# Two-stage network block: attention, experts, convolution, Fourier mixing and MLP

A Trainium2 kernel in raw Bass, and a series of changes to it. Each change is traced through the code, then its result is given.

Each engine has a `Lane` whose semaphore rises by one per marked instruction, and `wait` emits a wait only for a value the lane has not yet seen. Most products with split weight blocks run on TensorE as three bf16 products of high and low parts, gathered in PSUM banks that are reused only after their `bank_free` signal. `WeightStream` brings weight blocks by DMA into two staging slots, and ScalarE and GpSimd split those not marked raw into three slots of high and low parts. `rms` squares on ScalarE, sums on TensorE and scales on VectorE, through the four slots of `self.value` or straight into `fp32_out`. The first stage ends with 32 expert groups summed into `acc`; `second` runs the Fourier, convolution, neighbourhood and MLP parts, with `fence` between the larger phases.

## The inputs

The reference program's inputs, by name, type and shape:

~~~text
x: float32 [1, 512, 1024]
meta_tokens: float32 [16, 1024]
ln1_w: float32 [1, 1024]
w_in: float32 [1, 1024, 3104]
da_lambda_q1: float32 [1, 64]
da_lambda_k1: float32 [1, 64]
da_lambda_q2: float32 [1, 64]
da_lambda_k2: float32 [1, 64]
da_subln_w: float32 [1, 128]
gla_gate_w2_f: float32 [1, 16, 256]
gla_gate_b_f: float32 [1, 256]
gla_gate_w2_b: float32 [1, 16, 256]
gla_gate_b_b: float32 [1, 256]
gla_norm_w: float32 [1, 128]
w_out: float32 [1, 1024, 1024]
ln2_w: float32 [1, 1024]
peer_w_q: float32 [1, 1024, 2048]
peer_sub_keys: float32 [1, 8, 2, 128, 128]
peer_u: float32 [1, 16384, 1024]
peer_v: float32 [1, 16384, 1024]
final_norm_w: float32 [1024]
c_2: float32 [1, 1024]
ctx_2: float32 [1, 256, 1024]
c_ctx_2: float32 [1024]
ada_w_2: float32 [1, 1024, 6144]
ada_b_2: float32 [1, 6144]
norm1_g_2: float32 [1, 1024]
norm2_g_2: float32 [1, 1024]
w_in_2: float32 [1, 1024, 2304]
w_fourier_2: float32 [1, 256, 256]
conv_dw_w_2: float32 [1, 31, 256]
conv_dw_b_2: float32 [1, 256]
conv_norm_g_2: float32 [1, 256]
conv_norm_b_2: float32 [1, 256]
conv_pw_w_2: float32 [1, 256, 256]
conv_pw_b_2: float32 [1, 256]
na_rpb_2: float32 [1, 8, 15, 31]
w_out_2: float32 [1, 1024, 1024]
mlp_w1_2: float32 [1, 1024, 4096]
mlp_w2_2: float32 [1, 4096, 1024]
final_norm_g_2: float32 [1024]
~~~

## The kernel

This version passes the check below. Parts that the changes do not touch are left out, as marked.

~~~python
import math
from contextlib import ExitStack
import numpy as np
import concourse.bass as bass
import concourse.mybir as mybir
F32 = mybir.dt.float32
BF16 = mybir.dt.bfloat16
U32 = mybir.dt.uint32
ALU = mybir.AluOpType
ACT = mybir.ActivationFunctionType
AX = mybir.AxisListType
P = 128
D = 1024
KT = D // P
BANK = 512
SEQ, META = 512, 16
T = SEQ + META
HT = T // 2
DA_HEADS, DA_DIM, ROPE = 4, 64, 16
LAM_INIT = 0.8 - 0.6 * math.exp(0.0)
GLA_HEADS, GLA_RANK, GLA_TAU = 4, 16, 16.0
JT = 66
NJ = T // JT
LEAF = JT // 2
EPS, LN_EPS = 1e-6, 1e-5
PH, NK, TOPK = 8, 128, 16
PICKS = PH * TOPK
EG = 4
TC = 32
AHEAD = 18
GROUPS = [AHEAD] + list(range(AHEAD)) + list(range(AHEAD + 1, NK // EG))
OC = 16
CTX = 256
NH2, HD2 = 8, 64
GW, ROWS, WC, WR = 64, 8, 16, 8
NBIAS = 2 * ROWS - 2
TAPS = 31
FFT_CH, FFT_G = 256, 4
KEYS2 = SEQ + CTX
class Lane:
    def __init__(self, nc, engine, name):
        self.engine, self.sem = engine, nc.alloc_semaphore(name)
        self.count, self.seen = 0, {}
    def wait(self, *signals):
        for s in signals:
            if s is None:
                continue
            if isinstance(s, list):
                self.wait(*s)
                continue
            sem, value = s
            if self.seen.get(id(sem), 0) < value:
                self.engine.wait_ge(sem, value)
                self.seen[id(sem)] = value
    def mark(self, instruction):
        instruction.then_inc(self.sem, 1)
        self.count += 1
        return (self.sem, self.count)
    @property
    def now(self):
        return (self.sem, self.count) if self.count else None
class Core:
    def __init__(self, nc):
# ... lines 64 to 67 left out
        self.pool = Lane(nc, nc.gpsimd, "pool_steps")
        self.sp = Lane(nc, nc.sync, "sp_steps")
        self.psum = nc.alloc_psum_tensor("psum", [P, 8, BANK], F32)
        self.bank_free = [None] * 8
        self.dma_sems = {}
    def bank(self, i, n=BANK, m=P):
        return self.psum[0:m, i, 0:n]
    def dma(self, lane, name, out, in_, after=()):
        lane.wait(*after)
        if name not in self.dma_sems:
            self.dma_sems[name] = [self.nc.alloc_semaphore(name), 0]
        entry = self.dma_sems[name]
        lane.engine.dma_start(out, in_).then_inc(entry[0], 16)
        entry[1] += 16
        return (entry[0], entry[1])
    def fence(self):
        signals = [x.now for x in (self.pe, self.act, self.dve, self.pool)]
        for lane in (self.pe, self.act, self.dve, self.pool):
            lane.wait(*signals)
class Memory:
    def __init__(self, nc):
        self.nc, self.stack = nc, ExitStack()
    def __call__(self, name, shape, dtype=F32):
        return self.stack.enter_context(self.nc.sbuf_tensor(name, shape, dtype))
    def close(self):
        self.stack.close()
class WeightStream:
    STAGES, SPLITS = 2, 3
    SIZE = 4096
    def __init__(self, core, plan):
        nc = core.nc
        self.core, self.plan = core, plan
        self.stage = nc.alloc_sbuf_tensor("weight_stage", [P, self.STAGES, self.SIZE], F32)
        self.high = nc.alloc_sbuf_tensor("weight_high", [P, self.SPLITS, self.SIZE], BF16)
        self.low = nc.alloc_sbuf_tensor("weight_low", [P, self.SPLITS, self.SIZE], BF16)
        self.stage_free, self.used = {}, {}
        self.loaded, self.split_done = [], {}
        self.n_split = self.n_next = 0
        self.pump()
        self.split()
    def view(self, buf, slot, n):
        rows, cols = self.plan[n][1].shape[1], self.plan[n][1].shape[2]
        return buf[:, slot, 0:rows * cols].rearrange("p (r c) -> p r c", c=cols)
    def pump(self):
        while len(self.loaded) < len(self.plan):
            n = len(self.loaded)
            if n >= self.STAGES and n - self.STAGES not in self.stage_free:
                return
            slot = n % self.STAGES
            free = self.stage_free.get(n - self.STAGES, [])
            self.loaded.append(self.core.dma(self.core.sp, f"weights_in_{slot}",
                                             self.view(self.stage, slot, n), self.plan[n][1], free))
    def split(self):
        n = self.n_split
        self.n_split += 1
        if n >= len(self.plan) or self.plan[n][2]:
            return
        c, slot = self.core, n % self.SPLITS
        stage = self.view(self.stage, n % self.STAGES, n)
        high, low = self.view(self.high, slot, n), self.view(self.low, slot, n)
        free = self.used.get(n - self.SPLITS)
        c.act.wait(self.loaded[n], free)
        h = c.act.mark(c.nc.scalar.activation(high, stage, ACT.Copy))
        c.pool.wait(self.loaded[n], free, h)
        lo = c.pool.mark(c.nc.gpsimd.tensor_tensor(low, stage, high, ALU.subtract))
        self.stage_free[n] = [h, lo]
        self.split_done[n] = lo
        self.pump()
    def next(self, name):
        n = self.n_next
        assert self.plan[n][0] == name, (self.plan[n][0], name)
        self.n_next += 1
        self.split()
        if self.plan[n][2]:
            return self.view(self.stage, n % self.STAGES, n), None, self.loaded[n]
        return (self.view(self.high, n % self.SPLITS, n), self.view(self.low, n % self.SPLITS, n),
                self.split_done[n])
    def release(self, signal):
        n = self.n_next - 1
        self.used[n] = signal
        if self.plan[n][2]:
            self.stage_free[n] = [signal]
            self.pump()
def three_products(core, out, left, right, first, last):
    pairs = ((0, 0), (0, 1), (1, 0))
    for i, (a, b) in enumerate(pairs):
        ins = core.nc.tensor.matmul(out, left[a], right[b], start=first and i == 0,
                                    stop=last and i == len(pairs) - 1)
    return ins
def split_value(core, value, high, low, after):
    core.act.wait(*after)
    h = core.act.mark(core.nc.scalar.activation(high, value, ACT.Copy))
    core.dve.wait(h, *after)
    return core.dve.mark(core.nc.vector.tensor_tensor(low, value, high, ALU.subtract))
class Net:
    def __init__(self, nc, d, out, gate_dram, act_dram):
        self.nc, self.d, self.out, self.gate_dram, self.act_dram = nc, d, out, gate_dram, act_dram
        self.c = Core(nc)
        self.ring = 0
    def take(self, banks=(0, 1, 2, 3, 4, 5, 6, 7)):
        i = banks[self.ring % len(banks)]
        self.ring += 1
        self.c.pe.wait(self.c.bank_free[i])
        return i
    def take_pair(self, n=4):
        j = 2 * (self.ring % n)
        self.ring += 1
        self.c.pe.wait(self.c.bank_free[j], self.c.bank_free[j + 1])
        return j
    def free(self, i, signal):
        self.c.bank_free[i] = signal
    def pair(self, j, m=P, n=HT):
        return self.c.psum[0:m, j:j + 2, 0:n]
    def load(self, name, out, in_, after=()):
        return self.c.dma(self.c.pool, name, out, in_, after)
    def const(self, mem, name, shape):
        t = mem(name, shape)
        full = t[tuple(slice(0, n) for n in shape)]
        return t, self.load(f"in_{name}", full, self.d[name])
# ... lines 187 to 194 left out
    def inverse_root(self, dst, banks, n, scale, eps, after):
        c = self.c
        c.act.wait(*after)
        s = c.act.mark(c.nc.scalar.activation(dst, banks, ACT.Sqrt, bias=eps, scale=scale))
        c.dve.wait(s)
        return s, c.dve.mark(c.nc.vector.reciprocal(dst, dst))
    def norm_buffers(self, mem, tag, n):
        self.square = mem(f"{tag}_square", [P, 4, n])
        self.inverse = mem(f"{tag}_inverse", [P, n])
        self.value = mem(f"{tag}_value", [P, 4, n])
        self.square_free = [None] * 4
    def rms(self, x, n, gain, after, store, shift=None, fp32_out=None):
        c, nc = self.c, self.nc
        ranges = [(0, n)] if n <= BANK else [(0, HT), (HT, n)]
        sq, inv, val = self.square, self.inverse, self.value
        banks = [self.take() for _ in ranges]
        parts_free = c.pe.now
        for t in range(KT):
            c.act.wait(after[t % len(after)], self.square_free[t % 4])
            s = c.act.mark(nc.scalar.activation(sq[:, t % 4, 0:n], x[:, t, 0:n], ACT.Square))
            c.pe.wait(s)
            for b, (lo, hi) in zip(banks, ranges):
                ins = nc.tensor.matmul(c.bank(b, hi - lo), self.ones[:, :], sq[:, t % 4, lo:hi],
                                       start=t == 0, stop=t == KT - 1, skip_group_check=True)
            self.square_free[t % 4] = c.pe.mark(ins)
        for b, (lo, hi) in zip(banks, ranges):
            s, last = self.inverse_root(inv[:, lo:hi], c.bank(b, hi - lo), n, 1.0 / D,
                                        self.eps[:, 0:1], [c.pe.now, c.dve.now])
            self.free(b, s)
        done, scaled = [None] * KT, {}
        c.act.wait(parts_free)
        c.dve.wait(parts_free, last)
        for t in range(KT + 2):
            if t < KT:
                v = fp32_out[:, t, 0:n] if fp32_out is not None else val[:, t % 4, 0:n]
                c.dve.wait(done[t - 4] if t >= 4 else last)
                s = c.dve.mark(nc.vector.scalar_tensor_tensor(v, x[:, t, 0:n], gain(t), inv[:, 0:n],
                                                              ALU.mult, ALU.mult))
                if store is None:
                    done[t] = s
                    continue
                c.act.wait(s)
                h = c.act.mark(nc.scalar.activation(store[0][:, t, 0:n], v, ACT.Identity, scale=1.0,
                                                    bias=shift(t) if shift else 0.0))
                scaled[t] = (v, h)
            if store is not None and t >= 2:
                u = t - 2
                v, h = scaled[u]
                c.dve.wait(h)
                if shift is None:
                    ins = nc.vector.tensor_tensor(store[1][:, u, 0:n], v, store[0][:, u, 0:n], ALU.subtract)
                else:
                    ins = nc.vector.scalar_tensor_tensor(store[1][:, u, 0:n], v, shift(u),
                                                         store[0][:, u, 0:n], ALU.add, ALU.subtract)
                done[u] = c.dve.mark(ins)
        return done
# ... lines 251 to 260 left out
    def token_product(self, out, block, cols, parts, tokens):
        high, low, _ = block
        for k in range(KT):
            ins = three_products(self.c, out, (parts[0][:, k, tokens], parts[1][:, k, tokens]),
                                 (high[:, k, cols], low[:, k, cols]), k == 0, k == KT - 1)
        return ins
# ... lines 267 to 273 left out
    def build(self):
# ... lines 275 to 277 left out
        def weights(name, src, raw=False):
            plan.append((name, src, raw))
# ... lines 280 to 290 left out
        def up(g):
            weights("u", d["peer_u"][g].rearrange("p (t e) -> p t e", t=KT))
# ... lines 293 to 316 left out
        ready = [c.pool.now, self.load("in_identity", self.ident[:, :], d["identity"]),
                 self.load("in_columns", self.cols[:, :], d["columns"])]
        self.mod = sb("modulation", [P, 6 * KT, 2], F32)
        self.gain1 = sb("gain1", [P, KT, 2], F32)
        self.gain2 = sb("gain2", [P, KT], F32)
        self.cond = sb("condition", [P, KT, 2], F32)
# ... lines 323 to 332 left out
        self.second()
    def col(self, name, t=0):
        at = COLUMNS[name] + t
        return self.cols[:, at:at + 1]
    def mixer(self):
        c, nc, d = self.c, self.nc, self.d
        parts = (self.x_high, self.x_low)
        outer = Memory(nc)
        z = outer("z", [2 * GLA_RANK, T])
        gqk = outer("gla_qk", [P, 4, T])
        gv = outer("gla_v", [JT, NJ, 512])
        gr = self.h[:, 0:4, :]
        da = Memory(nc)
        dq = da("da_q", [P, 4, SEQ])
        dk = da("da_k", [P, 4, T])
        dv = da("da_v", [P, 5, 512])
        first = Memory(nc)
        self.norm_buffers(first, "norm1", T)
        h0 = first("tokens_in", [P, KT, T])
        landed = [self.load(f"in_tokens_{g}", h0[:, 2 * g:2 * g + 2, :], d["tokens"][:, 2 * g:2 * g + 2, :])
                  for g in range(4)]
        landed = [landed[t // 2] for t in range(KT)]
        xn = self.rms(h0, T, lambda t: self.col("ln1", t), landed, parts)
        cos, sin, swap = self.square[:, 0, :], self.square[:, 1, :], self.square[:, 2, 0:P]
        summed = list(self.square_free)
        self.rope = (cos, sin, swap, self.square[:, 3, :],
                     [self.load(f"in_{name}", dst, d[name], summed)
                      for name, dst in (("rope_cos", cos), ("rope_sin", sin), ("rope_swap", swap))])
        def keep(lane, dst, scale=1.0):
            def evacuate(psum, done):
                lane.wait(done)
                if lane is c.act:
                    return lane.mark(nc.scalar.activation(dst, psum, ACT.Identity, scale=scale))
                return lane.mark(nc.vector.tensor_scalar(dst, psum, scale, None, ALU.mult))
            return evacuate
        def full_columns(name, dst, n_tiles, m, scales):
            block = self.w.next(name)
            for f in range(n_tiles):
                for g in range(2):
                    tokens = slice(HT * g, HT * (g + 1))
                    lane = c.act if (f + g) % 2 else c.dve
                    done = self.linear(block, slice(P * f, P * f + m), parts, tokens, HT, m, xn,
                                       keep(lane, dst(f)[:, tokens], scales[f]))
            self.w.release(done)
        def seq_columns(name, dst):
            block = self.w.next(name)
            for f in range(4):
                lane = c.act if f % 2 else c.dve
                done = self.linear(block, slice(P * f, P * (f + 1)), parts, slice(META, T), SEQ, P,
                                   xn, keep(lane, dst[:, f, :]))
            self.w.release(done)
        def rows(name, dst, step, between=None):
            block = self.w.next(name)
            for j in range(-(-T // step)):
# ... lines 387 to 391 left out
                done = c.pe.mark(self.token_product(c.bank(i, 512, m), block, slice(0, 512), parts,
                                                    slice(step * j, step * j + m)))
                self.free(i, keep(c.act if j % 2 else c.dve, dst[0:m, j, :])(c.bank(i, 512, m), done))
            self.w.release(done)
        full_columns("z", lambda f: z, 1, 2 * GLA_RANK, [1.0])
        full_columns("gla_qk", lambda f: gqk[:, f, :], 4, P, [0.125, 0.125, 1.0, 1.0])
        rows("gla_v", gv, JT)
        seq_columns("gla_r", gr)
        seq_columns("da_q", dq)
        full_columns("da_k", lambda f: dk[:, f, :], 4, P, [1.0] * 4)
        self.rotate(dq, META)
        rows("da_v", dv, P, lambda: self.rotate(dk, 0))
        mixed_free = c.pe.now
        projected = [c.act.now, c.dve.now]
        c.fence()
        first.close()
        self.attention(dq, dk, dv, projected)
        da.close()
        self.linear_attention(z, gqk, gv, gr, projected, mixed_free)
        c.fence()
        late = Memory(nc)
        landed = self.load("in_residual", self.h[:, :, :], d["tokens"][:, :, META:T])
        mixed = c.dve.now
        self.added = []
        for g in range(2):
            block = self.w.next("w_out")
            for f in range(4):
                t = 4 * g + f
                def add(psum, done, t=t):
                    c.dve.wait(done, landed)
                    self.added.append(c.dve.mark(nc.vector.tensor_tensor(
                        self.h[:, t, :], psum, self.h[:, t, :], ALU.add)))
                    return self.added[-1]
# ... lines 425 to 454 left out
    def advance(self):
        if self.norming is not None:
            try:
                next(self.norming)
            except StopIteration:
                self.norming = None
    def start_norms(self):
        self.norming = self.head_normed = self.head_summed = self.head_read = None
    def finish_norm(self):
        while self.norming is not None:
            self.advance()
# ... lines 466 to 475 left out
    def modulation_block(self, banks):
# ... lines 477 to 508 left out
        self.w.release(summed)
        c.act.wait(summed, self.mod_turned if g else None)
        copied = c.act.mark(nc.scalar.activation(self.mod_rows[0:4, :], c.bank(i, BANK, 4), ACT.Copy))
        self.free(i, copied)
# ... lines 513 to 525 left out
    def linear_attention(self, z, gqk, gv, gr, projected, mixed_free):
# ... lines 527 to 577 left out
        def scale(unit):
# ... lines 579 to 586 left out
            rv = run.rearrange("p (b n) -> p b n", n=n)
            c.pool.wait(step_free.get(slot))
            x = c.pool.mark(nc.gpsimd.tensor_tensor(
                exponent.rearrange("p (b n) -> p b n", n=n), rv,
# ... lines 591 to 636 left out
        def scores(n):
# ... lines 638 to 650 left out
            lane = c.dve if mask is not None or x % 2 == 0 else c.act
            lane.wait(done, weight_free.get(n - 3))
            if mask is not None:
                for half in range(2):
# ... lines 655 to 727 left out
    def attention(self, dq, dk, dv, projected):
# ... lines 729 to 758 left out
        def scores(n):
            h, qt = steps[n]
            v = n % 2
            for m in range(2):
# ... lines 763 to 769 left out
                st = stat[:, v, :]
                c.dve.wait(done, mixed_at.get(n - 2))
                s = c.dve.mark(nc.vector.tensor_reduce(st[:, m:m + 1], self.pair(j), AX.XY, ALU.max))
                c.dve.wait(s)
                s = c.dve.mark(nc.vector.tensor_scalar(st[:, 2 + m:3 + m], st[:, m:m + 1], -scale, None, ALU.mult))
                c.act.wait(s, mixed_at.get(n - 2))
                s = c.act.mark(nc.scalar.activation(
                    e[:, v, m, :].rearrange("p (b n) -> p b n", n=HT), self.pair(j), ACT.Exp,
# ... lines 778 to 781 left out
        def mixing(n):
            v = n % 2
            st = stat[:, v, :]
            c.dve.wait(exped_at[n], turned_at.get(n - 2))
            s = c.dve.mark(nc.vector.reciprocal(st[:, 6:8], st[:, 4:6]))
            c.dve.wait(s)
# ... lines 788 to 792 left out
        def turning(n):
# ... lines 794 to 799 left out
            turned_at[n] = c.pe.mark(ins)
            c.act.wait(turned_at[n], applied_at.get(n - 2))
            s = c.act.mark(nc.scalar.activation(mix_t[:, v, 0:4, :].rearrange("p a b -> p (a b)"),
                                                c.bank(4), ACT.Copy))
# ... lines 804 to 843 left out
    def experts(self):
# ... lines 845 to 862 left out
        hid_low = mem("hidden_low", [P, 2, EG, SEQ], BF16)
        n_groups = NK // EG
        loaded, gated, hidden, hidden_free = {}, {}, {}, {}
        def load_group(n):
            g = GROUPS[n]
            signals = [c.dma(c.sp, f"gates_in_{n % 2}", gates[:, n % 2, :, :, :],
                             self.gate_dram[:, :, EG * g:EG * (g + 1), :].rearrange("c p b n -> p c b n"),
                             [self.gates_written, gated.get(n - 2)])]
            if g < AHEAD:
                signals.append(c.dma(c.sp, f"act_in_{n % 2}", act[:, n % 2, :, :],
                                     self.act_dram[EG * g:EG * (g + 1)].rearrange("b p n -> p b n"),
                                     [self.spilled[EG * g:EG * (g + 1)]]))
            loaded[n] = signals
        def gate_tile(n, b, after):
# ... lines 877 to 880 left out
            w = c.dve.mark(nc.vector.tensor_tensor(v, v, gates[:, slot, :, b, :], ALU.mult))
            gated[n] = hidden[n] = split_value(c, a, hid_high[:, slot, b, :], hid_low[:, slot, b, :],
                                               [w, hidden_free.get(n - 2)])
        def hidden_group(n):
            if GROUPS[n] < AHEAD:
                for b in range(EG):
                    gate_tile(n, b, None)
                return
            block = self.w.next("u")
            for b in range(EG):
                def evacuate(psum, done, b=b):
                    c.act.wait(done, gated.get(n - 2))
                    s = c.act.mark(nc.scalar.activation(act[:, n % 2, b, :], psum, ACT.Gelu))
                    computed.append((b, s))
                    return s
                computed = []
                done = self.linear(block, slice(P * b, P * (b + 1)), parts, slice(0, SEQ), SEQ, P,
                                   xn, evacuate)
                if n > 0:
                    gate_tile(n, *computed[0])
                else:
                    first_tiles.extend(computed)
            self.w.release(done)
            for b, s in first_tiles:
                gate_tile(n, b, s)
            first_tiles.clear()
        first_tiles = []
        def down(n):
            block = self.w.next("v")
            c.pe.wait(block[2], hidden[n])
            for t in range(KT):
                i = self.take()
                for b in range(EG):
                    ins = three_products(c, c.bank(i), (block[0][:, b, P * t:P * (t + 1)],
                                                        block[1][:, b, P * t:P * (t + 1)]),
                                         (hid_high[:, n % 2, b, :], hid_low[:, n % 2, b, :]),
                                         b == 0, b == EG - 1)
                done = c.pe.mark(ins)
                c.dve.wait(done)
                if n == 0:
                    s = c.dve.mark(nc.vector.tensor_copy(acc[:, t, :], c.bank(i)))
                else:
                    c.dve.wait(self.acc_at[t])
                    s = c.dve.mark(nc.vector.tensor_tensor(acc[:, t, :], c.bank(i), acc[:, t, :], ALU.add))
                self.acc_at[t] = s
                self.free(i, s)
            hidden_free[n] = done
            self.w.release(done)
        self.acc_at = [None] * KT
        load_group(0)
        load_group(1)
        hidden_group(0)
        for n in range(n_groups):
            if n + 1 < n_groups:
                hidden_group(n + 1)
            if n + 2 < n_groups:
                load_group(n + 2)
            down(n)
        self.added = []
        for t in range(KT):
            c.dve.wait(self.acc_at[t])
            self.added.append(c.dve.mark(nc.vector.tensor_tensor(self.h[:, t, :], self.h[:, t, :], acc[:, t, :],
                                                                 ALU.add)))
        c.fence()
        mem.close()
    def fill(self, n):
        c, nc = self.c, self.nc
        for tile in range(self.n_spilled, min(self.n_spilled + n, AHEAD * EG)):
            b, slot = tile % EG, tile % 4
            if b == 0:
                self.fill_block = self.w.next("u")
            def evacuate(psum, done):
                c.act.wait(done, self.spilled[tile - 4] if tile >= 4 else None)
                s = c.act.mark(nc.scalar.activation(self.spill[:, slot, :], psum, ACT.Gelu))
                self.spilled.append(c.dma(c.sp, f"act_out_{slot}", self.act_dram[tile],
                                          self.spill[:, slot, :], [s]))
                return s
            done = self.linear(self.fill_block, slice(P * b, P * (b + 1)), (self.x_high, self.x_low),
                               slice(0, SEQ), SEQ, P, self.xn, evacuate)
            if b == EG - 1:
                self.w.release(done)
            self.n_spilled += 1
    def route(self, parts, xn):
# ... lines 964 to 978 left out
                def keep(psum, done, hp=hp):
                    c.act.wait(done, query_free[hp % 2])
                    got[0] = c.act.mark(nc.scalar.activation(query[:, hp % 2, :], psum, ACT.Copy))
                    return got[0]
# ... lines 983 to 1009 left out
        LOW = -3.0e38
# ... lines 1011 to 1097 left out
        for n in range(SEQ // OC):
            v = n % 2
            tok = slice(OC * n, OC * (n + 1))
            def spread(x):
                return pick_b[:, x, tok].unsqueeze(1).to_broadcast([P, NK, OC])
            c.dve.wait(hot_free.get(n - 2))
            c.dve.mark(nc.vector.tensor_tensor(left[:, v, :, :], iota[:, :, :], spread(0), ALU.is_equal))
            s = c.dve.mark(nc.vector.tensor_tensor(right[:, v, :, :], iota[:, :, :], spread(1), ALU.is_equal))
# ... lines 1106 to 1110 left out
            for q in range(OC // 4):
# ... lines 1112 to 1119 left out
                lane = c.act
                lane.wait(done, mats_out.get(chunk - 2))
                dst = mats[:, chunk % 2, :, at:at + 4].rearrange("p b x -> p x b")
                src = c.bank(i).rearrange("p (x b) -> p x b", b=NK)
# ... lines 1124 to 1128 left out
            if half == TC // OC - 1:
                mats_out[chunk] = c.dma(c.sp, f"gates_out_{chunk % 2}", self.gate_dram[chunk],
                                        mats[:, chunk % 2, :, :], [s])
        self.gates_written = [mats_out[chunk], mats_out[chunk - 1]]
        c.fence()
        for lane in (c.pe, c.act, c.dve, c.pool):
            lane.wait(*self.gates_written)
# ... lines 1136 to 1138 left out
    def second(self):
        c, nc, d = self.c, self.nc, self.d
        parts = (self.x_high, self.x_low)
        outer = Memory(nc)
        self.norm_buffers(outer, "norm_2", SEQ)
        residual = self.rms(self.h, SEQ, lambda t: self.col("final1", t), self.added, None,
                            fp32_out=self.h)
        mod, gain1, gain2 = self.mod, self.gain1, self.gain2
        ctx_high = outer("ctx_high", [P, KT, CTX], BF16)
        ctx_low = outer("ctx_low", [P, KT, CTX], BF16)
        heads = Memory(nc)
        kt = heads("na_k", [P, 4, KEYS2])
        vt = heads("na_v", [P, KEYS2 // P, 512])
        qt = heads("na_q", [P, 4, SEQ])
        ctx = qt[:, :, :].rearrange("p f (a n) -> p (f a) n", n=CTX)
        landed = self.load("in_ctx", ctx, d["ctx"])
        c.act.wait(self.modulated)
        xn = self.rms(self.h, SEQ, lambda t: gain1[:, t, 0:1], residual, parts,
                      shift=lambda t: mod[:, t, 0:1])
        ctx_n = self.rms(ctx, CTX, lambda t: gain1[:, t, 1:2], [landed],
                         (ctx_high, ctx_low), shift=lambda t: mod[:, t, 1:2])
        fin = heads("fourier_x", [P, 2, SEQ])
        conv = heads("conv_padded", [P, 2, SEQ + 2 * (TAPS // 2)])
        gin = heads("conv_gate", [P, 2, SEQ])
        wf, wf_in = self.const(heads, "w_fourier", [P, 2, FFT_CH])
        pw, pw_in = self.const(heads, "conv_pw_w", [P, 2, 256])
        dft = Memory(nc)
        chan = self.mod_rows[:, 0:2 * P].rearrange("p (a b) -> p a b", a=2)
        chan_in = self.load("in_dft_channels", chan, d["dft_channels"])
        tok, tok_in = self.const(dft, "dft_tokens", [P, 2, 4, SEQ])
        transformed = self.value[:, 0:2, :]
        def keep(dst, func=ACT.Copy):
            def evacuate(psum, done):
                c.act.wait(done)
                return c.act.mark(nc.scalar.activation(dst, psum, func))
            return evacuate
        def columns(name, dsts):
            block = self.w.next(name)
            for f, dst in enumerate(dsts):
                done = self.linear(block, slice(P * f, P * (f + 1)), parts, slice(0, SEQ), SEQ, P, xn, keep(*dst))
            self.w.release(done)
        half = TAPS // 2
        zeroed = c.dve.mark(nc.vector.memset(conv[:, :, :], 0.0))
        c.act.wait(zeroed)
        columns("conv_in", [(conv[:, g, half:half + SEQ],) for g in range(2)]
                + [(gin[:, g, :], ACT.Sigmoid) for g in range(2)])
        taps = self.convolution(conv, gin)
        next(taps)
        columns("fourier_in", [(fin[:, f, :],) for f in range(2)])
        c.pe.wait(c.act.now, chan_in, tok_in)
        self.fourier(fin, chan, tok, vt[:, 0:4, :], transformed)
        block = self.w.next("k2")
        for f in range(4):
            cols = slice(P * f, P * (f + 1))
            self.linear(block, cols, parts, slice(0, SEQ), SEQ, P, xn, keep(kt[:, f, 0:SEQ]))
            done = self.linear(block, cols, (ctx_high, ctx_low), slice(0, CTX), CTX, P, ctx_n,
                               keep(kt[:, f, SEQ:KEYS2]))
        self.w.release(done)
        block = self.w.next("v2")
        c.act.wait(c.pe.now)
        for j in range(KEYS2 // P):
            src, at = (parts, P * j) if j < 4 else ((ctx_high, ctx_low), P * (j - 4))
            i = self.take()
            c.pe.wait(block[2])
            done = c.pe.mark(self.token_product(c.bank(i), block, slice(0, 512), src, slice(at, at + P)))
            self.free(i, keep(vt[:, j, :])(c.bank(i), done))
            if j in (1, 3, 5):
                next(taps)
        self.w.release(done)
        columns("q2", [(qt[:, f, :],) for f in range(4)])
        c.fence()
        dft.close()
        c.pe.wait(wf_in, pw_in)
        normed = self.square[:, 0:2, :]
        def small_outs():
            self.small_out(wf, transformed, 0, None)
            return self.small_out(pw, normed, 2, "conv_pw_b")
        self.neighbourhood(qt, kt, vt, small_outs)
        c.fence()
        heads.close()
        mixed = c.dve.now
        self.added = []
        for g in range(2):
            block = self.w.next("w_out_2")
            for f in range(4):
                t = 4 * g + f
                def add(psum, done, t=t):
                    c.dve.wait(done)
                    self.added.append(c.dve.mark(nc.vector.scalar_tensor_tensor(
                        self.h[:, t, :], psum, mod[:, 2 * KT + t, 0:1], self.h[:, t, :], ALU.mult, ALU.add)))
                    return self.added[-1]
                done = self.linear(block, slice(P * f, P * (f + 1)), parts, slice(0, SEQ), SEQ, P,
                                   [mixed], add)
            self.w.release(done)
        xn = self.rms(self.h, SEQ, lambda t: gain2[:, t:t + 1], self.added, parts,
                      shift=lambda t: mod[:, 3 * KT + t, 0:1])
        mem = Memory(nc)
        hid_high = mem("mlp_high", [P, 4 * KT, SEQ], BF16)
        hid_low = mem("mlp_low", [P, 4 * KT, SEQ], BF16)
        relu = self.square[:, 0:2, :]
        relu_free = [None, None]
        for g in range(8):
            block = self.w.next("mlp_1")
            for f in range(4):
                t = 4 * g + f
                def evacuate(psum, done, t=t):
                    r = relu[:, t % 2, :]
                    c.act.wait(done, relu_free[t % 2])
                    s = c.act.mark(nc.scalar.activation(r, psum, ACT.Relu))
                    c.dve.wait(s)
                    w = c.dve.mark(nc.vector.tensor_tensor(r, r, r, ALU.mult))
                    relu_free[t % 2] = split_value(c, r, hid_high[:, t, :], hid_low[:, t, :], [w])
                    return s
                done = self.linear(block, slice(P * f, P * (f + 1)), parts, slice(0, SEQ), SEQ, P,
                                   xn, evacuate)
            self.w.release(done)
        hidden = c.dve.now
        c.pe.wait(hidden, *c.bank_free)
        for g in range(8):
            block = self.w.next("mlp_2")
            c.pe.wait(block[2])
            for t in range(KT):
                for k in range(4):
                    ins = three_products(c, c.bank(t), (block[0][:, k, P * t:P * (t + 1)],
                                                        block[1][:, k, P * t:P * (t + 1)]),
                                         (hid_high[:, 4 * g + k, :], hid_low[:, 4 * g + k, :]),
                                         g == 0 and k == 0, g == 7 and k == 3)
                if g == 7:
                    done = c.pe.mark(ins)
                    c.dve.wait(done)
                    self.free(t, c.dve.mark(nc.vector.scalar_tensor_tensor(
                        self.h[:, t, :], c.bank(t), mod[:, 5 * KT + t, 0:1], self.h[:, t, :],
                        ALU.mult, ALU.add)))
            done = c.pe.mark(ins) if g < 7 else done
            self.w.release(done)
        c.fence()
        mem.close()
        self.rms(self.h, SEQ, lambda t: self.col("final2", t), [c.dve.now], None, fp32_out=self.h)
        stored = self.c.dma(c.sp, "out_stored", self.out, self.h[:, :, :], [c.dve.now])
        c.sp.wait(stored)
        outer.close()
    def fourier(self, x, chan, tok, place, f):
        c, nc = self.c, self.nc
        y = place.rearrange("p a (b n) -> p (a b) n", n=FFT_CH).rearrange("p (r t) n -> p r t n", r=2)
        for part in range(2):
            for t in range(4):
                i = self.take()
                for g in range(2):
                    ins = nc.tensor.matmul(self.c.psum[:, i, P * g:P * (g + 1)], x[:, g, P * t:P * (t + 1)],
                                           chan[:, part, :], start=True, stop=True)
                done = c.pe.mark(ins)
                c.act.wait(done)
                s = c.act.mark(nc.scalar.activation(y[:, part, t, :], c.bank(i, FFT_CH), ACT.Copy))
                self.free(i, s)
        c.pe.wait(s)
        for g in range(2):
            i = self.take()
            for part in range(2):
                for t in range(4):
                    ins = nc.tensor.matmul(c.bank(i), y[:, part, t, P * g:P * (g + 1)], tok[:, part, t, :],
                                           start=part == 0 and t == 0, stop=part == 1 and t == 3)
            done = c.pe.mark(ins)
            c.act.wait(done)
            s = c.act.mark(nc.scalar.activation(f[:, g, :], c.bank(i), ACT.Copy))
            self.free(i, s)
    def small_out(self, w, x, dst, bias):
# ... lines 1305 to 1307 left out
        for g in range(2):
# ... lines 1309 to 1313 left out
            s = c.act.mark(nc.scalar.activation(val[:, g, :], c.bank(i), ACT.Identity, scale=1.0,
                                                bias=self.col(bias, g) if bias else 0.0))
            self.free(i, s)
            done = split_value(c, val[:, g, :], self.x_high[:, dst + g, 0:SEQ],
                               self.x_low[:, dst + g, 0:SEQ], [s])
        return done
    def convolution(self, v, gate):
        c, nc = self.c, self.nc
        half = TAPS // 2
        y, sq = self.square[:, 0:2, :], self.square[:, 2:4, :]
        mean, inv = self.value[:, 3, :], self.inverse[:, 0:SEQ]
        c.dve.wait(c.act.now, c.pe.now)
        inner = v[:, :, half:half + SEQ]
        s = c.dve.mark(nc.vector.tensor_tensor(inner, inner, gate[:, :, :], ALU.mult))
        c.dve.wait(s)
        for tap in range(TAPS):
            for g in range(2):
                src = v[:, g, tap:tap + SEQ]
                at = COLUMNS["conv_w"] + TAPS * g + tap
                w = self.cols[:, at:at + 1]
                if tap == 0:
                    c.dve.mark(nc.vector.tensor_scalar(y[:, g, :], src, w, self.col("conv_b", g), ALU.mult, ALU.add))
                else:
                    c.dve.wait((c.dve.sem, c.dve.count - 1))
                    c.dve.mark(nc.vector.scalar_tensor_tensor(y[:, g, :], src, w, y[:, g, :], ALU.mult, ALU.add))
        convolved = c.dve.now
        yield
        i, summed = self.mean_square(lambda t: y[:, t, :], 2, SEQ, [convolved])
        c.act.wait(summed)
        s = c.act.mark(nc.scalar.activation(mean, c.bank(i), ACT.Copy, scale=1.0 / 256))
        self.free(i, s)
        c.dve.wait(s, convolved)
        for g in range(2):
            s = c.dve.mark(nc.vector.tensor_tensor(y[:, g, :], y[:, g, :], mean, ALU.subtract))
        c.act.wait(s)
        squared = c.act.mark(nc.scalar.activation(sq, y, ACT.Square))
        yield
        i, summed = self.mean_square(lambda t: sq[:, t, :], 2, SEQ, [squared])
        s, last = self.inverse_root(inv, c.bank(i), SEQ, 1.0 / 256, self.eps[:, 1:2], [summed])
        self.free(i, s)
        yield
        c.dve.wait(last)
        for g in range(2):
            s = c.dve.mark(nc.vector.tensor_tensor(y[:, g, :], y[:, g, :], inv, ALU.mult))
            c.act.wait(s)
            c.act.mark(nc.scalar.activation(y[:, g, :], y[:, g, :], ACT.Silu, scale=self.col("conv_ln_g", g),
                                            bias=self.col("conv_ln_b", g)))
        yield
    def neighbourhood(self, q, k, v, meanwhile):
# ... lines 1363 to 1375 left out
        def bias_in(h):
            bias_at[h] = self.load(f"bias_in_{h % 2}", bias[:, h % 2, :, :], d["bias"][h],
                                   [last_add.get(h - 2)])
        def bias_masked(h):
            c.dve.wait(mask_in, bias_at[h])
            bias_at[h] = c.dve.mark(nc.vector.tensor_tensor(
                bias[:, h % 2, :, :], bias[:, h % 2, :, :],
                mask[:, :].unsqueeze(1).to_broadcast([P, NBIAS, GW]), ALU.add))
        def scores(n):
# ... lines 1385 to 1393 left out
            st, es = stat[:, x, :], e[:, n % 3, :]
            c.dve.wait(done, turned_at.get(n - 3), bias_at[h], normed_at.get(n - 2))
            first = ROWS - 2 - 2 * t
            s = c.dve.mark(nc.vector.scalar_tensor_tensor(
# ... lines 1398 to 1416 left out
        def turning(n):
# ... lines 1418 to 1422 left out
            turned_at[n] = c.pe.mark(ins)
            c.act.wait(turned_at[n], applied_at.get(n - 2))
            s = c.act.mark(nc.scalar.activation(et[:, x, 0:4, :].rearrange("p a b -> p (a b)"), c.bank(4), ACT.Copy))
            self.free(4, s)
# ... lines 1427 to 1470 left out
_WIDTHS = (("ln1", KT), ("ln2", KT), ("final1", KT), ("da_norm", 1), ("gla_norm", 1), ("gate_b", 4),
# ... lines 1472 to 1477 left out
N_COLUMNS = _at
def shape_constants():
# ... lines 1480 to 1512 left out
    out["window"] = np.tile(np.where(seen, 0.0, -1e30).astype(np.float32), (2, 1))
    return out
def lay_out(inputs):
    g = {k: np.asarray(v) for k, v in inputs.items()}
    def tiles(x):
        return x.reshape((x.shape[0] // P, P) + x.shape[1:]).swapaxes(0, 1)
# ... lines 1519 to 1559 left out
def kernel(**inputs):
# ... lines 1561 to 1564 left out
    dram = {name: nc.dram_tensor(f"{name}_dram", a.shape, mybir.dt.from_np(a.dtype), kind="ExternalInput").ap()
            for name, a in arrays.items()}
    out = nc.dram_tensor("out_dram", (P, KT, SEQ), F32, kind="ExternalOutput").ap()
    gate_dram = nc.dram_tensor("gate_dram", (SEQ // TC, P, NK, TC), F32, kind="Internal").ap()
    act_dram = nc.dram_tensor("act_dram", (EG * AHEAD, P, SEQ), F32, kind="Internal").ap()
# ... lines 1570 to 1574 left out
~~~

## The check

Each version is built for the chip and then run in the instruction-level simulator with its race detector on. The run must end, and the outputs must be finite and agree with the reference within bounds. A version can fail by a data race (a PSUM bank conflict among them), a semaphore race, a deadlock, NaN or inf, wrong values, a read of memory that it has not written, or a refusal by the build. The simulator fills memory that was never written with NaN and refuses most reads of bytes that still belong to an earlier tile.

## Change 1, to the kernel above

~~~diff
--- before.py
+++ after.py
@@ -103,6 +103,8 @@
         self.stage_free, self.used = {}, {}
         self.loaded, self.split_done = [], {}
         self.n_split = self.n_next = 0
+    def start(self, inputs):
+        self.inputs = inputs
         self.pump()
         self.split()
     def view(self, buf, slot, n):
@@ -114,7 +116,7 @@
             if n >= self.STAGES and n - self.STAGES not in self.stage_free:
                 return
             slot = n % self.STAGES
-            free = self.stage_free.get(n - self.STAGES, [])
+            free = self.stage_free.get(n - self.STAGES, self.inputs if n else [])
             self.loaded.append(self.core.dma(self.core.sp, f"weights_in_{slot}",
                                              self.view(self.stage, slot, n), self.plan[n][1], free))
     def split(self):
@@ -351,6 +353,7 @@
         h0 = first("tokens_in", [P, KT, T])
         landed = [self.load(f"in_tokens_{g}", h0[:, 2 * g:2 * g + 2, :], d["tokens"][:, 2 * g:2 * g + 2, :])
                   for g in range(4)]
+        self.w.start(landed)
         landed = [landed[t // 2] for t in range(KT)]
         xn = self.rms(h0, T, lambda t: self.col("ln1", t), landed, parts)
         cos, sin, swap = self.square[:, 0, :], self.square[:, 1, :], self.square[:, 2, 0:P]
@@ -924,9 +927,14 @@
                     s = c.dve.mark(nc.vector.tensor_tensor(acc[:, t, :], c.bank(i), acc[:, t, :], ALU.add))
                 self.acc_at[t] = s
                 self.free(i, s)
+                if n == n_groups - 1:
+                    c.dve.wait(s)
+                    self.added.append(c.dve.mark(nc.vector.tensor_tensor(
+                        self.h[:, t, :], self.h[:, t, :], acc[:, t, :], ALU.add)))
             hidden_free[n] = done
             self.w.release(done)
         self.acc_at = [None] * KT
+        self.added = []
         load_group(0)
         load_group(1)
         hidden_group(0)
@@ -936,11 +944,6 @@
             if n + 2 < n_groups:
                 load_group(n + 2)
             down(n)
-        self.added = []
-        for t in range(KT):
-            c.dve.wait(self.acc_at[t])
-            self.added.append(c.dve.mark(nc.vector.tensor_tensor(self.h[:, t, :], self.h[:, t, :], acc[:, t, :],
-                                                                 ALU.add)))
         c.fence()
         mem.close()
     def fill(self, n):
@@ -1155,8 +1158,6 @@
         c.act.wait(self.modulated)
         xn = self.rms(self.h, SEQ, lambda t: gain1[:, t, 0:1], residual, parts,
                       shift=lambda t: mod[:, t, 0:1])
-        ctx_n = self.rms(ctx, CTX, lambda t: gain1[:, t, 1:2], [landed],
-                         (ctx_high, ctx_low), shift=lambda t: mod[:, t, 1:2])
         fin = heads("fourier_x", [P, 2, SEQ])
         conv = heads("conv_padded", [P, 2, SEQ + 2 * (TAPS // 2)])
         gin = heads("conv_gate", [P, 2, SEQ])
@@ -1182,10 +1183,13 @@
         c.act.wait(zeroed)
         columns("conv_in", [(conv[:, g, half:half + SEQ],) for g in range(2)]
                 + [(gin[:, g, :], ACT.Sigmoid) for g in range(2)])
+        ctx_n = self.rms(ctx, CTX, lambda t: gain1[:, t, 1:2], [landed],
+                         (ctx_high, ctx_low), shift=lambda t: mod[:, t, 1:2])
         taps = self.convolution(conv, gin)
         next(taps)
         columns("fourier_in", [(fin[:, f, :],) for f in range(2)])
         c.pe.wait(c.act.now, chan_in, tok_in)
+        c.act.wait(*ctx_n)
         self.fourier(fin, chan, tok, vt[:, 0:4, :], transformed)
         block = self.w.next("k2")
         for f in range(4):
~~~

The change starts the weight stream from `mixer`, moves the final `acc` additions into `down`, and moves the `ctx` norm after `conv_in` with a ScalarE wait on `ctx_n`. Two things are to be checked: whether `start` runs before anything takes a block from the stream, and whether VectorE's reads of `self.value` in the moved norm finish before `fourier` writes `transformed`.

`start` is called in `mixer` right after the token loads, and the lines above it there allocate buffers and issue loads. The first printed `next` after it is `full_columns("z", ...)`, behind the norm. `start` pumps blocks 0 and 1: block 0 gets `[]`, block 1 gets `self.inputs`, and later blocks need a `stage_free` entry. The token loads were issued from GpSimd's queue with no `after`, so SyncE's wait for them depends on no weight block. The first block is split before it is taken.

In the moved norm VectorE ends with the subtractions of `u = 5`, 6 and 7, and `done[u]` marks each one. `transformed` is slots 0 and 1 of `self.value`, last read by `u = 4` and `u = 5`. `c.act.wait(*ctx_n)` makes ScalarE wait for all eight signals before `fourier` issues its copies, so both reads are finished.

The additions in `down` replace the loop: `self.added` is emptied before the groups, `c.dve.wait(s)` orders each read of `acc`, and every tile enters `self.h` once.

Verdict: it passes the check.

Result: the version passed the check.

## Change 2, on top of change 1

~~~diff
--- before.py
+++ after.py
@@ -1257,6 +1257,7 @@
                                    xn, evacuate)
             self.w.release(done)
         hidden = c.dve.now
+        added = []
         c.pe.wait(hidden, *c.bank_free)
         for g in range(8):
             block = self.w.next("mlp_2")
@@ -1270,16 +1271,18 @@
                 if g == 7:
                     done = c.pe.mark(ins)
                     c.dve.wait(done)
-                    self.free(t, c.dve.mark(nc.vector.scalar_tensor_tensor(
+                    added.append(c.dve.mark(nc.vector.scalar_tensor_tensor(
                         self.h[:, t, :], c.bank(t), mod[:, 5 * KT + t, 0:1], self.h[:, t, :],
                         ALU.mult, ALU.add)))
+                    self.free(t, added[-1])
             done = c.pe.mark(ins) if g < 7 else done
             self.w.release(done)
-        c.fence()
+        c.act.wait(hidden)
+        done = self.rms(self.h, SEQ, lambda t: self.col("final2", t), added, None, fp32_out=self.h)
+        for t in range(0, KT, 2):
+            stored = self.c.dma(c.sp, "out_stored", self.out[:, t:t + 2, :], self.h[:, t:t + 2, :], [done[t + 1]])
+        c.sp.wait(stored)
         mem.close()
-        self.rms(self.h, SEQ, lambda t: self.col("final2", t), [c.dve.now], None, fp32_out=self.h)
-        stored = self.c.dma(c.sp, "out_stored", self.out, self.h[:, :, :], [c.dve.now])
-        c.sp.wait(stored)
         outer.close()
     def fourier(self, x, chan, tok, place, f):
         c, nc = self.c, self.nc
~~~

The change replaces the fence before the final `rms` with waits on `hidden` and per-tile `added` signals, and stores the output in four DMAs. Two things are to be checked: whether all VectorE accesses to `relu` finish before the final `rms` overwrites `self.square`, and whether the last wait on `out_stored` covers all four stores, each issued after its two tiles are written.

`relu` is slots 0 and 1 of `self.square`. VectorE touches it in the multiply `r, r, r` and in the subtraction of `split_value`, and that subtraction waits for ScalarE's copy `h`. `hidden = c.dve.now` is taken after the last of the 32 tiles, so `c.act.wait(hidden)` puts every access to `relu` before the first `ACT.Square` of the final `rms`. Each square also waits for `added[t]`, its tile's last write. `inverse_root` waits for `c.dve.now` before it overwrites `inv`, and `take` waits for the bank's entry in `bank_free`, now the `added` signal of the tile that the bank held.

With `store` equal to `None`, `done[t]` marks the write of `self.h[:, t, :]`. The store of tiles `t` and `t + 1` waits for `done[t + 1]`, and VectorE's queue is FIFO with one increment per instruction, so `done[t]` has landed too. The four stores raise `out_stored` by 16 each, so `stored` ends at 64. The Trainium skill, "DMA: Bandwidth & Descriptors", says only the full count means all data landed; 64 needs every increment of all four.

Verdict: it passes the check.

Result: the version passed the check.

## Change 3, on top of change 2

~~~diff
--- before.py
+++ after.py
@@ -116,7 +116,7 @@
             if n >= self.STAGES and n - self.STAGES not in self.stage_free:
                 return
             slot = n % self.STAGES
-            free = self.stage_free.get(n - self.STAGES, self.inputs if n else [])
+            free = self.stage_free.get(n - self.STAGES, [])
             self.loaded.append(self.core.dma(self.core.sp, f"weights_in_{slot}",
                                              self.view(self.stage, slot, n), self.plan[n][1], free))
     def split(self):
@@ -927,14 +927,9 @@
                     s = c.dve.mark(nc.vector.tensor_tensor(acc[:, t, :], c.bank(i), acc[:, t, :], ALU.add))
                 self.acc_at[t] = s
                 self.free(i, s)
-                if n == n_groups - 1:
-                    c.dve.wait(s)
-                    self.added.append(c.dve.mark(nc.vector.tensor_tensor(
-                        self.h[:, t, :], self.h[:, t, :], acc[:, t, :], ALU.add)))
             hidden_free[n] = done
             self.w.release(done)
         self.acc_at = [None] * KT
-        self.added = []
         load_group(0)
         load_group(1)
         hidden_group(0)
@@ -944,6 +939,11 @@
             if n + 2 < n_groups:
                 load_group(n + 2)
             down(n)
+        self.added = []
+        for t in range(KT):
+            c.dve.wait(self.acc_at[t])
+            self.added.append(c.dve.mark(nc.vector.tensor_tensor(self.h[:, t, :], self.h[:, t, :], acc[:, t, :],
+                                                                 ALU.add)))
         c.fence()
         mem.close()
     def fill(self, n):
@@ -1158,6 +1158,8 @@
         c.act.wait(self.modulated)
         xn = self.rms(self.h, SEQ, lambda t: gain1[:, t, 0:1], residual, parts,
                       shift=lambda t: mod[:, t, 0:1])
+        ctx_n = self.rms(ctx, CTX, lambda t: gain1[:, t, 1:2], [landed],
+                         (ctx_high, ctx_low), shift=lambda t: mod[:, t, 1:2])
         fin = heads("fourier_x", [P, 2, SEQ])
         conv = heads("conv_padded", [P, 2, SEQ + 2 * (TAPS // 2)])
         gin = heads("conv_gate", [P, 2, SEQ])
@@ -1183,8 +1185,6 @@
         c.act.wait(zeroed)
         columns("conv_in", [(conv[:, g, half:half + SEQ],) for g in range(2)]
                 + [(gin[:, g, :], ACT.Sigmoid) for g in range(2)])
-        ctx_n = self.rms(ctx, CTX, lambda t: gain1[:, t, 1:2], [landed],
-                         (ctx_high, ctx_low), shift=lambda t: mod[:, t, 1:2])
         taps = self.convolution(conv, gin)
         next(taps)
         columns("fourier_in", [(fin[:, f, :],) for f in range(2)])
~~~

The change drops the input wait on early weight loads, returns the `acc` additions to a loop after the groups, and returns the `ctx` norm to before `conv_in`. Two things are to be checked: whether each tile of `acc` is added to `self.h` once with its signal in `self.added`, and whether the `ctx` norm's reads of `self.value` precede the write of `transformed`.

`down` no longer adds into `self.h`; it sums into `acc` and records `self.acc_at[t]`. After the groups `self.added` is emptied, and the loop adds each of the eight tiles into `self.h` behind `c.dve.wait(self.acc_at[t])`. That wait covers the last sum of the tile and, by its higher count, VectorE's earlier writes of `self.h`. Every tile enters once, and `self.added` holds eight signals of last writes for the `rms` in `second`.

The `ctx` norm ends with VectorE's subtraction of `u = 7`, and `zeroed` marks the `memset` that VectorE issues after it. Slots 0 and 1 of `self.value` are last read by `u = 4` and `u = 5`, both with lower counts. `c.act.wait(zeroed)` precedes `conv_in`, so ScalarE is behind all these reads long before `fourier` writes `transformed`. `c.act.wait(*ctx_n)` remains and asks for counts already seen.

In `pump` the dropped default served only block 1. Staging slot 1 has no earlier block, so its first load with `[]` overwrites nothing in use.

Verdict: it passes the check.

Result: the version passed the check.

## Change 4, on top of change 2

~~~diff
--- before.py
+++ after.py
@@ -934,7 +934,6 @@
             hidden_free[n] = done
             self.w.release(done)
         self.acc_at = [None] * KT
-        self.added = []
         load_group(0)
         load_group(1)
         hidden_group(0)
@@ -944,6 +943,11 @@
             if n + 2 < n_groups:
                 load_group(n + 2)
             down(n)
+        self.added = []
+        for t in range(KT):
+            c.dve.wait(self.acc_at[t])
+            self.added.append(c.dve.mark(nc.vector.tensor_tensor(self.h[:, t, :], self.h[:, t, :], acc[:, t, :],
+                                                                 ALU.add)))
         c.fence()
         mem.close()
     def fill(self, n):
~~~

The change removes the reset of `self.added` before the groups and puts a reset and a loop adding `acc` into `self.h` after them. Two things are to be checked: whether `down` and the loop together add each tile of `acc` to `self.h` exactly once, and whether `self.added` then gives `second` a signal for the last write of each tile.

In the version it starts from, `down` adds each of the eight tiles of `acc` into `self.h` when `n == n_groups - 1`, and the diff leaves that in place. The new loop adds the same eight tiles again, so each enters twice and the sum is wrong.

`self.added = []` now follows the groups, which discards what `down` appended. The loop's eight signals each mark the later write of their tile, so `second` receives usable signals.

The order inside the loop fails before any output is compared. With B as VectorE's count on entering the last `down`, tile `t` has its sum at B+2t+1, which is `acc_at[t]`, and its `self.h` write at B+2t+2. VectorE's highest wait on itself is `c.dve.wait(s)` at `t = 7`, for B+15. The loop's waits ask for no more, so none is emitted. At `t = 7` the loop reads the tile that B+16 writes, and nothing has waited for B+16: a data race. The Trainium skill, "VectorE: DVE Perf Modes", measured one instruction between as enough; seven stand here, so a chip is harmed by the doubled sum.

Verdict: it fails with a data race.

Result: the version failed with a data race.

~~~text
RaceCondition: Single-core race (core 0)
READ(residual) without proper synchronization with prior op WRITE(residual) which is DVE instruction #1719, but this READ is only synchronized with DVE instructions through #1718.
Prior Instruction I-16500 : DVE TensorTensor wait:S[dve_steps]>=1718 out=[dt.float32@residual_set+3584:[[4096, 128], [1, 512]]] in=[dt.float32@residual_set+3584:[[4096, 128], [1, 512]], dt.float32@expert_sum_set+3584:[[4096, 128], [1, 512]]] op=AluOpType.add  update:S[dve_steps]++1
Current Instruction I-16508 : DVE TensorTensor out=[dt.float32@residual_set+3584:[[4096, 128], [1, 512]]] in=[dt.float32@residual_set+3584:[[4096, 128], [1, 512]], dt.float32@expert_sum_set+3584:[[4096, 128], [1, 512]]] op=AluOpType.add  update:S[dve_steps]++1
~~~

## Change 5, on top of change 2

~~~diff
--- before.py
+++ after.py
@@ -1189,7 +1189,6 @@
         next(taps)
         columns("fourier_in", [(fin[:, f, :],) for f in range(2)])
         c.pe.wait(c.act.now, chan_in, tok_in)
-        c.act.wait(*ctx_n)
         self.fourier(fin, chan, tok, vt[:, 0:4, :], transformed)
         block = self.w.next("k2")
         for f in range(4):
~~~

The change removes ScalarE's wait on `ctx_n` before the call of `fourier`. Two things are to be checked: whether VectorE's last reads of `self.value` in the `ctx` norm are still ordered before ScalarE writes `transformed`, and whether the `k2` and `v2` products still wait for `ctx_high` and `ctx_low` to be complete.

In the version it starts from, the `ctx` norm stands after `c.act.wait(zeroed)` and `conv_in`. Its last multiply, `t = 7`, is followed on VectorE by the subtractions of `u = 5`, 6 and 7. `u = 5` reads `val` slot 1, since 5 % 4 = 1. ScalarE's last wait on VectorE in the norm is for that multiply, so it covers `u = 4` in slot 0 but not `u = 5`.

From there to `fourier` no printed line makes ScalarE wait on VectorE again. `next(taps)` issues VectorE work only, and `keep` waits for TensorE, whose `fourier_in` products use the parts under `xn`. In `fourier` ScalarE again waits only for `done` from TensorE. Its write of `f[:, 1, :]`, slot 1 of `self.value`, can start while `u = 5` still reads that slot. This is a data race.

The other place is untouched: `k2` still hands `ctx_n` to `linear` with `(ctx_high, ctx_low)`, and the `v2` products follow on the same TensorE lane. The fault lies only in `transformed`.

Verdict: it fails with a data race.

Result: the version failed with a data race.

~~~text
RaceCondition: Single-core race (core 0)
WRITE(norm_2_value) without proper synchronization with prior op READ(norm_2_value) which is DVE instruction #1761, but this WRITE is only synchronized with DVE instructions through #1760.
Prior Instruction I-16847 : DVE TensorScalarPtr wait:S[act_steps]>=789 out=[dt.bfloat16@ctx_low_set+1280:[[2048, 128], [1, 256]]] in=[dt.float32@norm_2_value_set+512:[[2048, 128], [1, 256]], dt.float32@modulation_set+11:[[96, 128], [1, 1]], dt.bfloat16@ctx_high_set+1280:[[2048, 128], [1, 256]]] op0=AluOpType.add reverse0=False op1=AluOpType.subtract reverse1=False apply_transpose=False is_tensor_scalar_addr=False is_scalar_tensor_tensor=True is_tensor_tensor_scan=False negate_second_output=False  update:S[dve_steps]++1
[cut]
~~~
